# A change to a kernel

A Trainium2 kernel in raw Bass. Each change is traced through the code before it is run; then its result is given, and at the end why.

## The inputs

From the reference program:

~~~python
D_MODEL = 1024
BATCH = 1
SEQ = 256
DEPTH = 1
PLE_DIM = 256
EPS = 1e-6
SSD_HEADS = 16
SSD_HEAD_DIM = 64
SSD_INNER = SSD_HEADS * SSD_HEAD_DIM
SSD_GROUPS = 2
SSD_STATE = 64
SSD_CONV = 4
SSD_CHUNK = 128
SSD_CONV_CH = SSD_INNER + 2 * SSD_GROUPS * SSD_STATE
ATT_HEADS = 16
ATT_HEAD_DIM = 64
ATT_INNER = ATT_HEADS * ATT_HEAD_DIM
MOBA_BLOCK = 256
MOBA_TOPK = 3
MOBA_QCHUNK = 16
ROPE_THETA = 10000.0
IN_SPLITS = (SSD_INNER, SSD_CONV_CH, SSD_HEADS, ATT_INNER, ATT_INNER, ATT_INNER, D_MODEL, D_MODEL)
IN_WIDTH = 7440
N_GROUPS = 4
EXPERTS_PER_GROUP = 8
TOPK_IN_GROUP = 2
D_EXPERT = 256
HY_WIDTH = 512
HY_ORDER = 2
SHORT_CONV = 3
FILTER_EMB = 33
FILTER_HIDDEN = 64
DECAY_TARGET = 1e-2
FAST_DECAY = 0.3
SLOW_DECAY = 1.5
MIN_DECAY = math.log(DECAY_TARGET) / SLOW_DECAY
MAX_DECAY = math.log(DECAY_TARGET) / FAST_DECAY
MLA_HEADS = 8
QK_NOPE = 64
QK_ROPE = 32
QK_DIM = QK_NOPE + QK_ROPE
V_DIM = 64
Q_LORA = 384
KV_LORA = 256
ATTN_WIDTH = MLA_HEADS * V_DIM
def setup_inputs(seed=0):
    out = dict(first_inputs(seed))
    for name, value in second_inputs(seed + 1).items():
        if name != "x":
            out[name + "_2"] = value
    return out
def setup_inputs(seed=0):
    import zlib
    import numpy as np
    out = dict(_drawn_inputs(seed))
    spreads = {}
    factors = {'b_router_group': 8.0,
     'b_router_expert': 3.567,
     'ple_norm_w': 6.897,
     'g_norm_2': 8.0,
     'b_gate_2': 8.0,
     'b_short_2': 8.0,
     'b_f1_2': 8.0,
     'freq_1_2': 8.0,
     'b_f2_2': 8.0,
     'freq_2_2': 8.0,
     'hy_bias_2': 3.079,
     'g_cq_2': 64.0,
     'g_ckv_2': 64.0,
     'g_qn_2': 64.0,
     'g_kn_2': 64.0}
    for name, (base, spread) in spreads.items():
        noise = np.random.default_rng([zlib.crc32(name.encode()), seed]).standard_normal(out[name].shape)
        drawn = base * np.exp(spread * noise) if base else spread * noise
        out[name] = __import__('jax').numpy.asarray(drawn.astype(out[name].dtype))
    for name, factor in factors.items():
        out[name] = (out[name] * factor).astype(out[name].dtype)
    return out
~~~

## The kernel

This version passes the check below. Parts that the changes do not touch are left out, as marked.

~~~python
import math
from collections import deque
from contextlib import ExitStack, nullcontext
import numpy as np
import concourse.bass as bass
from concourse import mybir
F32 = mybir.dt.float32
F32R = mybir.dt.float32r
I32 = mybir.dt.int32
U32 = mybir.dt.uint32
ALU = mybir.AluOpType
ACT = mybir.ActivationFunctionType
AX = mybir.AxisListType
L = 256
D = 1024
# ... lines 16 to 20 left out
CAP = 32
# ... lines 22 to 33 left out
def constants():
# ... lines 35 to 41 left out
    one["iota"] = np.tile(np.arange(float(CAP)), (128, 1))
    half = np.arange(32, dtype=np.float32)
# ... lines 44 to 60 left out
    lo, hi = math.log(1e-2) / 1.5, math.log(1e-2) / 0.3
# ... lines 62 to 77 left out
        self.sem, self.n, self.value, self.passed = sem, 0, {}, {}
    def mark(self, *events, by=1):
        self.n += by
        for event in events:
            self.value[event] = self.n
        return by
    def after(self, e, event):
        return 1 if isinstance(e, Counting) else self.value[event]
    def wait_ge(self, e, *events):
        if isinstance(e, Counting):
            return
        v = max([self.value[event] for event in events], default=self.n)
        if self.passed.get(e.engine, 0) < v:
            self.passed[e.engine] = v
            e.wait_ge(self.sem, v)
# ... lines 93 to 104 left out
class Ring:
    def __init__(self, e, banks, where):
        self.e, self.banks, self.where = e, banks, where
        self.of, self.i, self.held = range(8), 0, {}
    def take(self, name, drainer, at=None):
        if at is None:
            at = self.of[self.i % len(self.of)]
            self.i += 1
        if at in self.held:
            signal, event = self.held[at]
            signal.wait_ge(self.e, event)
        self.held[at] = (drainer, name)
        self.where[name] = at
        return self.banks[at]
# ... lines 119 to 126 left out
def program(nc, A, out):
    ctx = ExitStack()
    with ctx:
        signal = lambda name: Signal(ctx.enter_context(nc.semaphore(name)))
        sb = lambda name, shape, dt=F32: ctx.enter_context(nc.sbuf_tensor(name, shape, dt))
        mm, ac, ve, po = signal("s_mm"), signal("s_ac"), signal("s_ve"), signal("s_po")
        hi, lo = signal("s_hi"), signal("s_lo")
# ... lines 134 to 153 left out
        X = sb("X", [128, 2, D])
        c1 = sb("c1", [128, sum(n for _, n in CONSTS + CONSTS1)])
        C = {}
# ... lines 157 to 173 left out
        where = {}
        pb = lambda name: banks[where[name]]
        banks_fb = lambda i: banks[where["fallback"][i]]
        ident = C["ident"]
        anw, mnw, snw, gw, sums = (sm(8) for _ in range(5))
# ... lines 179 to 192 left out
        mark = spos[0]
        ang, rn, rr, cosv, sinv = (sm(2, 32) for _ in range(5))
        dt, e1, u1, m1, dA, d1, r1 = (sm(2, 16) for _ in range(7))
# ... lines 196 to 199 left out
        lg = sm(2, 36)
        mark, spos[0] = spos[0], mark
# ... lines 202 to 207 left out
        cs, flag = sm(16), sm(1, dt=I32)
        rg, rg_turned, rf2 = sm(2), sm(2), sm(2)
        most, any_ = sm(1), sm(1)
        hs8 = [sm(2, 8), sm(2, 8)]
        mh8, nhq = sm(2, 8), sm(2, 8)
        wr = sb("wr", [128, 8, 36])
        WR = tuple(x[:, 0:288].rearrange("p (c n) -> p c n", c=8) for x in HD_)
# ... lines 215 to 230 left out
        OT, MT = (tuple(arena_r[:, o:o + 2048].rearrange("p (c l) -> p c l", c=8) for o in (hi_at, 0))
# ... lines 232 to 237 left out
        iota, hyb = C["iota"], rt_[0:1, 1024:2048]
        XNh, XNl = (x.rearrange("p c l -> p (c l)").rearrange("p (t d) -> p t d", t=2) for x in HT)
        lgT = sg_[0:36, 0:256]
        XG = [x.rearrange("p (c e) -> p c e", c=8) for x in (X.rearrange("p t d -> p (t d)"), arena[:, 6144:8192])]
        P = [cv_r[:, o:o + 512].rearrange("p (t e l) -> p t e l", t=2, e=8) for o in (0, 512)]
# ... lines 243 to 246 left out
        sel, slot, over = (HDf[1][:, o:o + 64].rearrange("p (t e) -> p t e", t=2) for o in (1088, 1152, 1216))
# ... lines 248 to 279 left out
        KK = arena[:, 15168:16704].rearrange("p (t d) -> p t d", t=2)
# ... lines 281 to 304 left out
        w_in, wso, wao, wo, w2, wpl, wpg, wuq, wukv, whn, wa2, wo2 = (m2(n) for n in (
# ... lines 306 to 309 left out
        tiles, chunk_at, last_in = [], {}, {}
# ... lines 311 to 350 left out
        ring, buffer_of, held_before, held_last = deque(), {}, {}, {}
# ... lines 352 to 374 left out
        def tile_parts(k):
            c, n = tiles[k]["shape"]
            return tuple(x[:, tiles[k]["slot"], 0:c * n].rearrange("p (c n) -> p c n", c=c) for x in (WH, WL))
        def tile_flat(k):
            c, n = tiles[k]["shape"]
            s = tiles[k]["slot"]
# ... lines 381 to 391 left out
                    before = tiles[self.k]["before"]
# ... lines 393 to 416 left out
        def tensor(e):
            ring = Ring(e, banks, where)
            todo = Steps()
            def mul(o, l, r, start=True, stop=True):
                return e.matmul(o, l, r, start=start, stop=stop, skip_group_check=True)
            def mul3(o, l, r, start, stop):
                mul(o, l[0], r[0], start, False)
                mul(o, l[1], r[0], False, False)
                return mul(o, l[0], r[1], False, stop)
            def turn(o, i):
                k = i.shape[0]
                return e.transpose(o, i, ident[0:k, 0:k])
            def gemm_chunk(name, key, c, o, lhs, ready, turned=False):
                k, j, last = chunk_at[key][c]
# ... lines 431 to 450 left out
            def channels(key, names, n, ready, drainers, within=None):
                o = [ring.take(name, by) for name, by in zip(names, drainers)]
                for c in range(8):
                    k, j, last = chunk_at[key][c]
                    lo.wait_ge(e, k)
# ... lines 456 to 468 left out
            def transposed(name, src, kc, turned=False, rows="(p c)", ready=None):
                for j in range(0, kc, 2):
# ... lines 471 to 480 left out
                    ins.then_inc(mm.sem, mm.mark((name, "T", j)))
# ... lines 482 to 488 left out
            turn(ring.take("colp", ve)[:, 0:114], rows[0:114, :]).then_inc(mm.sem, mm.mark("colp"))
# ... lines 490 to 496 left out
            turn(o[:, 16:32], dtT[:, 128:256]).then_inc(mm.sem, mm.mark("dt"))
# ... lines 498 to 508 left out
            turn(o[:, 0:128], XBC[:, 8, 0:128]).then_inc(mm.sem, mm.mark("bn"))
# ... lines 510 to 514 left out
            mul(o[:, 32:48], one, dA[:, 0, :]).then_inc(mm.sem, mm.mark("cum"))
            gemm(("v", 0), ("v", 0), HT, "n1", (ve, ac), [where[("xs", t, 0)] for t in range(2)])
            for n, src in (("q", Q), ("k", K)):
                ve.wait_ge(e, (n, 0), (n, 1))
                for j0 in range(0, 8, 2):
# ... lines 520 to 524 left out
                    ins.then_inc(mm.sem, mm.mark((n + "T", j0)))
# ... lines 526 to 535 left out
            for g, by in enumerate((ve, ac)):
                o = ring.take(("pv", g), by)
                mul(o[:, :], BN, XE[:, g * 512:g * 512 + 512]).then_inc(mm.sem, mm.mark(("pv", g)))
# ... lines 539 to 558 left out
            def values(h):
# ... lines 560 to 567 left out
                mul(held_o[1][:, hc:hc + 64], pv[:, 256:384], V[:, 1, h * 64:h * 64 + 64], False, True).then_inc(
# ... lines 569 to 590 left out
            def attended_T(js):
                for j in js:
# ... lines 593 to 598 left out
                    ins.then_inc(mm.sem, mm.mark(("oT", "T", j)))
            def states(t, g):
# ... lines 601 to 605 left out
                if t == 1:
# ... lines 607 to 609 left out
                    mul(o[:, :], XBC[g * 64:g * 64 + 64, 9, 128:256], PV[g * 64:g * 64 + 64, :]).then_inc(
                        mm.sem, mm.mark(("yi", g)))
            def halves_T(name, src, half, ready):
                ve.wait_ge(e, ready)
                for j in (4 * half, 4 * half + 2):
                    o = ring.take((name, "T", j), ve)
                    for c in (j, j + 1):
                        for t in range(2):
                            o_ = (c - j) * 256 + t * 128
                            ins = turn(o[:, o_:o_ + 128], src[:, t, c * 128:c * 128 + 128])
                    ins.then_inc(mm.sem, mm.mark((name, "T", j)))
            ring.of, ring.i = range(6), 0
# ... lines 622 to 633 left out
            ring.of = range(8)
# ... lines 635 to 638 left out
            gemm(("wso", 0), ("wso", 0), HT, "yT", (ve, ve))
            def gemm_around(key, lhs, ready, at, between):
                o = [ring.take((key, t), ve) for t in range(2)]
                for c in range(8):
                    gemm_chunk(key, key, c, o, lhs, ready)
                    if c == at:
# ... lines 645 to 661 stand in the diff
            ring.of, ring.i = [i for i in [*apart, where["lg"]] if i not in acc], 0
            o = ring.take("lgT", ve)
            ac.wait_ge(e, "lg")
            for t in range(2):
                ins = turn(o[:, t * 36:t * 36 + 36], lgT[:, t * 128:t * 128 + 128])
            ins.then_inc(mm.sem, mm.mark("lgT"))
            for i in range(4):
                mul(held_acc[i][:, :], ident, X[:, i // 2, 512 * (i % 2):512 * (i % 2) + 512], True, False).then_inc(
                    mm.sem, mm.mark("x acc"))
            o = ring.take("rank", ve)
            ve.wait_ge(e, "sel")
            mul(o[:, 0:32], C["tri"], sel[:, 0, :])
# ... lines 674 to 691 stand in the diff
                o = ring.take(("pt", q), ve)
                for t in range(2):
                    turn(o[:, t * 128:t * 128 + 128], pv[t])
                ve.wait_ge(e, "comb")
                for t in range(2):
                    ins = mul(o[:, 256:260], pv[t], comb[:, t, 4 * q:4 * q + 4], t == 0, t == 1)
# ... lines 698 to 700 left out
                i = buffer_of[name]
                d_expert[i].wait_ge(e, name)
                return held[i].rearrange("p (c n) -> p c n", c=chunks)
            def first(q, m):
# ... lines 705 to 714 stand in the diff
                                  held_tile((m, q, g), 8)[:, c, :], c == 0, c == 7)
                ins.then_inc(mm.sem, mm.mark((m, q)))
            def hidden_T(q):
                o = ring.take(("hid", q), ve)
                ve.wait_ge(e, ("gu", q))
                for c in range(2):
                    ins = turn(o[:, c * 128:c * 128 + 128], HG[q % 2][:, c:c + 255:2])
                ins.then_inc(mm.sem, mm.mark(("hid", q)))
            def down(q):
                o = [ring.take(("yb", q, h), ve, at=yb[h]) for h in range(2)]
                ve.wait_ge(e, ("hid", q))
                for h in range(2):
                    for c in range(2):
                        for g in range(4):
                            ins = mul(o[h][CAP * g:CAP * g + CAP, :], HGT[q % 2][:, c, CAP * g:CAP * g + CAP],
                                      held_tile(("down", q, g), 2)[:, c, 512 * h:512 * h + 512], c == 0, c == 1)
                    ins.then_inc(mm.sem, mm.mark(("down", q, h), *([("down", q)] if h else [])))
            def scatter(q):
                ve.wait_ge(e, ("pt", q))
                for h in range(2):
                    ve.wait_ge(e, ("yb", q, h))
                    for t in range(2):
                        for y in (YH, YL):
                            ins = mul(held_acc[2 * t + h][:, :], PTt[q % 4][:, t * 128:t * 128 + 128],
                                      y[:, 512 * h:512 * h + 512], False, q == 7 and y is YL)
                    ins.then_inc(mm.sem, mm.mark(("sc", q, h)))
            def filter_layer(n, wgt, src):
                o = ring.take(("fh", n), ve)
                mul(o[0:64, 0:256], wgt, src).then_inc(mm.sem, mm.mark(("fh", n)))
# ... lines 744 to 771 left out
            def overflow():
                where["fallback"] = tuple(ring.of)
                fb = [banks[i] for i in ring.of]
                ve.wait_ge(e, "flag")
                with e.If(e.value_load(flag[0:1, :], min_val=0, max_val=1) > 0):
                    e.wait_ge(ac.sem, ac.after(e, ("px", 1, 1)))
                    e.wait_ge(ve.sem, ve.after(e, ("px", 1, 0)))
                    for c in range(8):
                        if c >= 2:
                            e.wait_ge(fac.sem, fac.after(e, ("T", c - 2)))
                        for i, x in enumerate(XNs):
                            for t in range(2):
                                ins = turn(fb[c % 2][:, i * 256 + t * 128:i * 256 + t * 128 + 128],
                                           x[:, t, slice(c, c + 127 * 8 + 1, 8)])
                        ins.then_inc(fmm.sem, fmm.mark(("T", c)))
                    e.wait_ge(fac.sem, fac.after(e, ("T", 7)))
                    for x in range(32):
# ... lines 789 to 791 left out
                        for j in range(2):
                            for f in range(2):
                                for c in range(8):
                                    for p_ in range(2):
                                        ins = mul(fb[j][:, 256 * f:256 * f + 256], FGU[j][:, c, f:f + 255:2],
# ... lines 797 to 799 left out
                        for t in range(2):
                            for h in range(2):
                                for c in range(2):
                                    ins = mul(fb[h][:, :], FHID[:, c, t * 128:t * 128 + 128],
                                              FD[:, c, 512 * h:512 * h + 512], c == 0, c == 1)
                            ins.then_inc(fmm.sem, fmm.mark(("down", x, t)))
# ... lines 806 to 818 stand in the diff
                slots(q)
# ... lines 820 to 825 stand in the diff
                if q == 1:
                    d_late.wait_ge(e, "in")
                    o = ring.take("col2", ve)
                    turn(o[0:64, 0:4], rows2[:, :])
                    turn(o[:, 4:22], rows3[:, :]).then_inc(mm.sem, mm.mark("col2"))
# ... lines 831 to 842 left out
                if q == 1:
                    d_c2.wait_ge(e, "in")
                    d_filt.wait_ge(e, "in")
                    filter_layer(0, f1[:, :], C["zT"][0:33, :])
# ... lines 847 to 864 left out
            def gate_rows(t, chunks):
                for c in chunks:
                    k, j, last = chunk_at[("wpg", 1)][c]
                    lo.wait_ge(e, k)
# ... lines 869 to 873 left out
            def rows_of(j, t):
# ... lines 875 to 878 left out
                if t:
                    ins.then_inc(mm.sem, mm.mark(("ng", "T", j)))
# ... lines 881 to 1039 left out
        def scalar(e):
# ... lines 1041 to 1046 left out
                    if tiles[k]["before"] is not None:
                        mm.wait_ge(e, ("tile", tiles[k]["before"]))
                    elif k >= dense_again:
                        i = held_split + 2 * emptied.index(tiles[k]["slot"])
# ... lines 1051 to 1058 left out
            def high(name, dst, kc, w=None, after=None, first=0):
                if after:
                    mm.wait_ge(e, after)
                for j in range(first, kc, 2):
                    m = min(2, kc - j)
                    mm.wait_ge(e, (name, "T", j))
                    h_ = dst[0][:, j:j + m, :]
                    ps = pb((name, "T", j))[:, 0:m * 256].rearrange("p (c l) -> p c l", c=m)
                    if w is None:
                        e.activation(h_, ps, ACT.Copy).then_inc(ac.sem, ac.mark((name, "hi", j)))
# ... lines 1069 to 1072 left out
            def drain(name, dst, f, n=512, by=None):
                for t in range(2):
                    mm.wait_ge(e, (name, t))
                    scale = 1.0 if by is None else by[:, t:t + 1]
                    e.activation(dst[:, t, :], pb((name, t))[:, 0:n], f, scale=scale).then_inc(ac.sem, ac.mark((name, t)))
            def drain_t(name, dst):
                mm.wait_ge(e, name)
                e.activation(dst, pb(name)[:, 0:dst.shape[1]], ACT.Copy).then_inc(ac.sem, ac.mark(name))
            def filled(name, c):
# ... lines 1082 to 1086 left out
                if name == ("z", 0):
                    drain(name, Z[:, :, 0:512], ACT.Copy)
                elif name == ("z", 1):
                    drain(name, Z[:, :, 512:1024], ACT.Copy)
                elif name[0] == "g":
                    mm.wait_ge(e, ("s", 15))
                    drain(name, (GS, GA)[i // 2][:, :, 512 * (i % 2):512 * (i % 2) + 512], ACT.Copy)
                elif name == "cq":
                    ve.wait_ge(e, ("ks", 7), "rg")
                    drain(name, CQ, ACT.Copy, 384, rg)
                elif name == "ck":
                    ve.wait_ge(e, ("z", 1))
                    drain(name, CK, ACT.Copy, 288, rg)
# ... lines 1100 to 1133 left out
            for i, gs in enumerate(((0, 1, 2, 3), (4, 5, 6, 7), (9, 8))):
                weights(chunk_at[("cx", i)][0][0] + 1)
                weights(used(("cx", i)))
                if i == 2:
                    mm.wait_ge(e, "dtT")
                    e.activation(dtT, pb("dtT")[0:16, 0:256], ACT.Copy).then_inc(ac.sem, ac.mark("dtT"))
# ... lines 1140 to 1150 left out
            ve.wait_ge(e, "e1")
            e.activation(e1, e1, ACT.Exp).then_inc(ac.sem, ac.mark("e1"))
# ... lines 1153 to 1166 left out
            for n, dst in (("qT", QT), ("kT", KT)):
                for j0 in (2, 6):
                    mm.wait_ge(e, (n, j0))
                    e.activation(dst[:, j0:j0 + 2, :], pb((n, j0))[:, :].rearrange("p (j l) -> p j l", j=2),
                                 ACT.Copy).then_inc(ac.sem, ac.mark((n, j0)))
# ... lines 1172 to 1176 left out
            e.activation(CB[:, 1:4:2, :], pb(("cb", 1))[:, 0:256].rearrange("p (i l) -> p i l", i=2),
                         ACT.Copy).then_inc(ac.sem, ac.mark(("cb", 1)))
            mm.wait_ge(e, ("pv", 1))
            e.activation(PV[64:128, :], pb(("pv", 1))[64:128, :], ACT.Copy).then_inc(ac.sem, ac.mark(("pv", 1)))
            weights(used(("v", 1)))
            d_wr.wait_ge(e, "in")
            e.activation(WR[0][:, :, :], wr[:, :, :], ACT.Copy).then_inc(ac.sem, ac.mark("wr"))
# ... lines 1184 to 1205 left out
            for k in range(5):
# ... lines 1207 to 1215 left out
                if k in (1, 2):
                    high("oT", OT, 4 * k, after=("pv1", 15), first=4 * k - 4)
# ... lines 1218 to 1233 left out
            high("yT", HT, 8, snw, after=(("g", 3), 1))
# ... lines 1235 to 1237 left out
            high("mT", MT, 4, after=(("wao", 1), 1))
            weights(used(("wso", 1)))
            high("mT", MT, 8, first=4)
            weights(used_before(("wo", 0), 4))
# ... lines 1242 to 1248 stand in the diff
            mm.wait_ge(e, "lg")
            e.activation(lgT, pb("lg")[0:36, 0:256], ACT.Copy).then_inc(ac.sem, ac.mark("lg"))
            po.wait_ge(e, ("rs", "nm"))
            for t in range(2):
                e.activation(XNh[:, t, :], X[:, t, :], ACT.Copy, scale=ss[:, t:t + 1]).then_inc(
                    ac.sem, ac.mark(("xh", t), "xh"))
# ... lines 1255 to 1257 left out
                    ac.sem, ac.mark("ge"))
            ve.wait_ge(e, "w1")
            e.activation(w1[:, :, 1:2], w1[:, :, 1:2], ACT.Exp).then_inc(ac.sem, ac.mark("w1"))
            def gather(q, j):
# ... lines 1262 to 1272 stand in the diff
                        e.wait_ge(fmm.sem, fmm.after(e, ("T", c)))
                        for i in range(2):
                            ins = e.activation(FT[i][:, c, :], banks_fb(c % 2)[:, i * 256:i * 256 + 256], ACT.Copy,
                                               scale=mnw[:, c:c + 1])
                        ins.then_inc(fac.sem, fac.mark(("T", c)))
# ... lines 1278 to 1287 left out
            def spectrum(c):
                _, _, o_, _ = SPECTRA[c]
                mm.wait_ge(e, ("ks", c - 1))
                e.activation((KI, KR)[c // 4][:, 0, o_ * 512:o_ * 512 + 512], pb(("ks", c - 1))[:, :], ACT.Copy).then_inc(
                    ac.sem, ac.mark(("ks", c - 1)))
# ... lines 1293 to 1298 stand in the diff
                if q == 0:
                    cst2, flat = A["cst2"], lambda n: A[n].rearrange("a k n -> (a k) n")
                    for cut in (slice(0, 1024), slice(2112, cst2.shape[1])):
# ... lines 1302 to 1309 left out
                if q == 7:
                    for i in range(2):
                        mm.wait_ge(e, ("px", i, 1))
                        e.activation(PX[1][:, 512 * i:512 * i + 512], pb(("px", i, 1))[:, :], ACT.Copy).then_inc(
# ... lines 1314 to 1317 left out
                for h in range(2):
                    mm.wait_ge(e, ("down", q, h))
                    sl = slice(512 * h, 512 * h + 512)
                    e.activation(YH[:, sl], pb(("yb", q, h))[:, :], ACT.Copy, scale=cs[:, q:q + 1]).then_inc(
# ... lines 1322 to 1325 left out
                if q == 1:
                    mm.wait_ge(e, "pT")
                    e.activation(PT_, pb("pT")[:, :].rearrange("p (c l) -> p c l", c=2), ACT.Copy).then_inc(
# ... lines 1329 to 1333 left out
            for i in range(2):
                mm.wait_ge(e, ("sc", 7, i))
                e.activation(X[:, 0, 512 * i:512 * i + 512], pb(("acc", i))[:, :], ACT.Copy).then_inc(
# ... lines 1337 to 1340 left out
            e.activation(XN[:, 0, :], X[:, 0, :], ACT.Square, accum_out=ss[:, 0:1]).then_inc(ac.sem, ac.mark(("sq", "np")))
# ... lines 1342 to 1345 left out
            def gate(i, t):
# ... lines 1347 to 1349 left out
                e.activation(SG[:, t, :], pb((("wpg", i), t))[:, :], ACT.Sigmoid, scale=ss[:, t:t + 1]).then_inc(
# ... lines 1351 to 1375 left out
            def conv_T(i):
                mm.wait_ge(e, ("u", i, 1))
                e.activation(U[:, 1, i, :], pb(("u", i, 1))[:, :], ACT.Copy).then_inc(ac.sem, ac.mark(("u", i, 1)))
# ... lines 1379 to 1383 left out
            mm.wait_ge(e, ("ng", "T", 6))
            for t in range(2):
                e.activation(X[:, t, :], XN[:, t, :], ACT.Copy, scale=norm_of["nf"][:, t:t + 1]).then_inc(
# ... lines 1387 to 1421 left out
            for i in range(2):
# ... lines 1423 to 1425 left out
                e.activation(h8(KK[:, 1, 384 * i:384 * i + 384], 96)[:, :, 0:64], ps[:, :, 0:64], ACT.Copy).then_inc(
                    ac.sem, ac.mark(("kk", i)))
                e.activation(h8(V2[:, 1, 256 * i:256 * i + 256], 64), ps[:, :, 64:128], ACT.Copy).then_inc(
                    ac.sem, ac.mark((("kv", i), 1)))
            mm.wait_ge(e, ("ckT", "T", 0))
# ... lines 1431 to 1456 left out
            def heads(h):
# ... lines 1458 to 1464 left out
                e.activation(KH[:, s, :], pb(("hd", h))[0:96, 256:512], ACT.Copy).then_inc(ac.sem, ac.mark(("hd", h)))
# ... lines 1466 to 1495 left out
        def vector(e):
# ... lines 1497 to 1643 left out
            e.scalar_tensor_tensor(out=e1, in0=m1, scalar=-2.0, in1=dt, op0=ALU.mult, op1=ALU.add).then_inc(
                ve.sem, own("e1"))
            ac.wait_ge(e, "e1")
            e.tensor_scalar(u1, e1, 1.0, None, ALU.add).then_inc(ve.sem, own("u1"))
# ... lines 1648 to 1695 left out
            ac.wait_ge(e, "wr")
            e.tensor_tensor(WR[1][:, :, :], wr[:, :, :], WR[0][:, :, :].bitcast(F32), ALU.subtract).then_inc(
                ve.sem, own("wr"))
# ... lines 1699 to 1711 left out
            def divided(h):
                ac.wait_ge(e, ("e", h))
                for t in range(2):
# ... lines 1715 to 1718 left out
                    e.tensor_tensor(hd(O[:, t, (h - 7) * 64:(h + 1) * 64]), hd(pb(("o", h // 8, t))[:, :]),
                                    rs.unsqueeze(2).to_broadcast([128, 8, 64]), ALU.mult).then_inc(
# ... lines 1721 to 1799 left out
            for i in range(2):
# ... lines 1801 to 1808 left out
                if i == 0:
                    low("yT", HT, 8, snw)
            for i in range(2):
                for t in range(2):
                    cut = slice(512 * i, 512 * i + 512)
# ... lines 1814 to 1820 left out
                if i == 0:
                    weights(used(("wso", 0)))
                    weights(used_before(("wso", 1), 4))
                    low("mT", MT, 4)
            low("mT", MT, 8, first=4)
            weights(used(("wso", 1)))
            weights(used_before(("wo", 0), 4))
            def residual(name, i, event):
                for t in range(2):
# ... lines 1830 to 1836 stand in the diff
            residual(("wo", 1), 1, ("x mix", 1))
            ve.wait_ge(e, ("x mix", 1))
            e.memset(g8, -3.0e38).then_inc(ve.sem, own("g8"))
            norm_sum("nm", X, cv_[:, :])
            low("nm", HT, 8, mnc, first=4)
            rnm = norm_of["nm"]
            def gather_low(t):
                ac.wait_ge(e, ("xh", t))
                e.scalar_tensor_tensor(out=XNl[:, t, :], in0=X[:, t, :], scalar=rnm[:, t:t + 1],
                                       in1=XNh[:, t, :].bitcast(F32), op0=ALU.mult, op1=ALU.subtract).then_inc(
                    ve.sem, ve.mark(("xl", t)))
            po.wait_ge(e, ("rs", "nm"))
# ... lines 1849 to 1854 left out
            for t in range(2):
                e.scalar_tensor_tensor(out=lg[:, t, 4:36], in0=pb("lgT")[:, t * 36 + 4:t * 36 + 36],
                                       scalar=rnm[:, t:t + 1], in1=rb[:, 4:36], op0=ALU.mult, op1=ALU.add).then_inc(
                    ve.sem, ve.mark("lgT", "lg"))
# ... lines 1859 to 1867 left out
            e.tensor_tensor(goh, iota[:, 0:4].unsqueeze(1).to_broadcast([128, 2, 4]),
                            gf[:, :, 0:1].to_broadcast([128, 2, 4]), ALU.is_equal).then_inc(ve.sem, own("goh"))
            ve.wait_ge(e, "goh", "lg")
# ... lines 1871 to 1873 left out
            e.tensor_tensor(by_group(es), by_group(lg[:, :, 4:36]), chosen, ALU.mult).then_inc(ve.sem, own("es"))
# ... lines 1875 to 1887 left out
            for i, o_ in enumerate((o1, o2)):
                e.tensor_tensor(o_, iota[:, 0:8].unsqueeze(1).to_broadcast([128, 2, 8]),
                                ef[:, :, i:i + 1].to_broadcast([128, 2, 8]), ALU.is_equal).then_inc(ve.sem, own("o12"))
            ve.wait_ge(e, "o12")
            e.tensor_tensor(e8, o1, o2, ALU.add).then_inc(ve.sem, own("both"))
            ve.wait_ge(e, "both")
            e.tensor_tensor(by_group(sel), chosen, in_group(e8), ALU.mult).then_inc(ve.sem, own("sel"))
            e.tensor_tensor(ge, g8[:, :, 0:4], gm[:, :, 0:1].to_broadcast([128, 2, 4]), ALU.subtract).then_inc(
                ve.sem, own("ge"))
            e.tensor_tensor(w1[:, :, 1:2], em[:, :, 1:2], em[:, :, 0:1], ALU.subtract).then_inc(ve.sem, own("w1"))
            gather_low(0)
            mm.wait_ge(e, "rank")
            e.tensor_tensor(sel, pb("rank")[:, 0:64].rearrange("p (t e) -> p t e", t=2), sel, ALU.mult).then_inc(
# ... lines 1901 to 1916 stand in the diff
                kv = KF[t][:, i * 512:i * 512 + 512]
                mm.wait_ge(e, ("kf", n))
                d_c2.wait_ge(e, "in")
                e.tensor_tensor(kv, pb(("kf", n))[:, :], C["decay"][:, t * 512:t * 512 + 512], ALU.mult).then_inc(
                    ve.sem, ve.mark(("kf", n)))
                if t == 0 and i % 2 == 0:
                    d_hyb.wait_ge(e, "in")
                    ve.wait_ge(e, ("kf", n))
# ... lines 1925 to 1932 stand in the diff
            ac.wait_ge(e, "ge", "w1")
            e.reciprocal(gs_, gs_).then_inc(ve.sem, own("gs"))
            e.tensor_scalar(w1[:, :, 0:1], w1[:, :, 1:2], 1.0, None, ALU.add).then_inc(ve.sem, own("w1b"))
# ... lines 1936 to 1940 left out
            e.tensor_tensor(w1, w1, gs_.unsqueeze(2).to_broadcast([128, 2, 2]), ALU.mult).then_inc(ve.sem, own("w1e"))
            ve.wait_ge(e, "w1e")
            for i, o_ in enumerate((o1, o2)):
                e.tensor_tensor(o_, o_, w1[:, :, i:i + 1].to_broadcast([128, 2, 8]), ALU.mult).then_inc(
                    ve.sem, own("o12b"))
            ve.wait_ge(e, "o12b")
# ... lines 1947 to 1961 stand in the diff
                    for x in range(32):
                        e.wait_ge(fac.sem, fac.after(e, x))
                        e.tensor_tensor(FHID, FSU, banks_fb(1)[:, :].rearrange("p (f l) -> p f l", f=2), ALU.mult).then_inc(
                            fve.sem, fve.mark(("hid", x)))
                        for t in range(2):
                            e.wait_ge(fmm.sem, fmm.after(e, ("down", x, t)))
                            for h in range(2):
                                av = pb(("acc", 2 * t + h))[:, :]
                                part = sg_[:, 0:512]
                                e.tensor_scalar(part, banks_fb(h)[:, :], over[:, t, x:x + 1], None, ALU.mult).then_inc(
# ... lines 1972 to 1977 left out
                            ins.then_inc(fve.sem, fve.mark(("x", x) if t else ("half", x)))
# ... lines 1979 to 1992 left out
            for q in range(8):
# ... lines 1994 to 1997 left out
                for g in range(4):
                    e.tensor_copy(cs[CAP * g:CAP * g + CAP, q:q + 1],
                                  pb(("pt", q))[CAP * g:CAP * g + CAP, 256 + g:257 + g])
                e.tensor_copy(PTt[q % 4], pb(("pt", q))[:, 0:256]).then_inc(ve.sem, ve.mark(("pt", q)))
# ... lines 2002 to 2007 stand in the diff
                if q in (1, 3):
                    ranks(q // 2 + 2)
                if q == 1:
# ... lines 2011 to 2028 left out
                for h in range(2):
                    sl = slice(512 * h, 512 * h + 512)
                    ac.wait_ge(e, ("yh", q, h))
                    e.scalar_tensor_tensor(out=YL[:, sl], in0=pb(("yb", q, h))[:, :], scalar=cs[:, q:q + 1],
                                           in1=YH[:, sl].bitcast(F32), op0=ALU.mult, op1=ALU.subtract).then_inc(
                        ve.sem, ve.mark(("yb", q, h)))
# ... lines 2035 to 2049 left out
            for i in range(2):
                mm.wait_ge(e, ("sc", 7, i))
                e.tensor_copy(X[:, 1, 512 * i:512 * i + 512], pb(("acc", 2 + i))[:, :]).then_inc(
# ... lines 2053 to 2059 left out
            def gated(i, t):
# ... lines 2061 to 2065 left out
                e.tensor_tensor(X[:, t, cut], X[:, t, cut], SG[:, t, :], ALU.add).then_inc(
# ... lines 2067 to 2078 left out
            for t in range(2):
                e.tensor_tensor(XN[:, t, :], X[:, t, :], fw, ALU.mult).then_inc(ve.sem, ve.mark(("z", t)))
# ... lines 2081 to 2171 left out
            for t in range(2):
                e.tensor_copy(h8(KK[:, t, :], 96)[:, :, 64:96],
                              CK[:, t, 256:288].unsqueeze(1).to_broadcast([128, 8, 32])).then_inc(ve.sem, own("kr"))
            e.memset(mh8, -0.5).then_inc(ve.sem, own("mh8"))
            def head_sums():
                for i in range(2):
                    hsv = hs8[i].rearrange("p t h -> p (t h)")
                    ac.wait_ge(e, ("sqs", i))
                    e.tensor_reduce(hsv, sq.rearrange("p t (h d) -> p (t h) d", d=96), AX.X, ALU.add).then_inc(
# ... lines 2181 to 2189 left out
            def key_norm():
                sv = KK.rearrange("p t (h d) -> p (t h) d", d=96)
# ... lines 2192 to 2453 left out
~~~

## The check

Each version is built for the chip and then run in the instruction-level simulator with its race detector on. The run must end, and the outputs must be finite and agree with the reference within bounds. A version can fail by a data race, a semaphore race, a deadlock, NaN or inf, wrong values, a read of memory that it has not written, or a refusal by the build. The simulator fills memory that was never written with NaN and refuses most reads of bytes that still belong to an earlier tile.

## Change 1, to the kernel above

~~~diff
--- before.py
+++ after.py
@@ -645,17 +645,47 @@
                         between()
             gemm_around(("wso", 1), HT, "yT", 4, lambda: halves_T("mT", MG, 0, ("mg", 0)))
             gemm_around(("wo", 0), MT, "mT", 2, lambda: halves_T("mT", MG, 1, ("mg", 1)))
-            gemm_around(("wo", 1), MT, "mT", 4, lambda: halves_T("nm", X, 0, ("x mix", 0)))
-            o = ring.take("lg", ac)
-            ve.wait_ge(e, "wr")
-            for half in range(2):
+            def last_product():
+                o = [ring.take((("wo", 1), t), ve) for t in range(2)]
+                for t in range(2):
+                    for c in range(8):
+                        k, j, last = chunk_at[("wo", 1)][c]
+                        lo.wait_ge(e, k)
+                        ve.wait_ge(e, ("mT", c))
+                        w = tuple(x[:, j, :] for x in tile_parts(k))
+                        ins = mul3(o[t][:, :], tuple(x[:, c, t * 128:t * 128 + 128] for x in MT), w, c == 0, c == 7)
+                        if c == 7 or t and last:
+                            ins.then_inc(mm.sem, mm.mark(*([(("wo", 1), t)] if c == 7 else []),
+                                                         *([("tile", k)] if t and last else [])))
+                        if (t, c) == (0, 4):
+                            halves_T("nm", X, 0, ("x mix", 0))
+                        if (t, c) == (1, 3):
+                            router(0)
+                        if (t, c) == (1, 6):
+                            right_T(0)
+            def router(half):
+                if half == 0:
+                    ring.take("lg", ac)
+                    ve.wait_ge(e, "wr")
                 for c in range(4 * half, 4 * half + 4):
                     ve.wait_ge(e, ("nm", c))
-                    ins = mul3(o[0:36, 0:256], tuple(x[:, c, :] for x in WR), tuple(x[:, c, :] for x in HT), c == 0,
+                    ins = mul3(pb("lg")[0:36, 0:256], tuple(x[:, c, :] for x in WR), tuple(x[:, c, :] for x in HT), c == 0,
                                c == 7)
-                if half == 0:
-                    halves_T("nm", X, 1, ("x mix", 1))
-            ins.then_inc(mm.sem, mm.mark("lg"))
+                if half:
+                    ins.then_inc(mm.sem, mm.mark("lg"))
+            def right_T(t):
+                ve.wait_ge(e, ("x mix", 1, t))
+                for j in (4, 6):
+                    if t == 0:
+                        ring.take(("nm", "T", j), ve)
+                    for c in (j, j + 1):
+                        o_ = (c - j) * 256 + t * 128
+                        ins = turn(pb(("nm", "T", j))[:, o_:o_ + 128], X[:, t, c * 128:c * 128 + 128])
+                    if t:
+                        ins.then_inc(mm.sem, mm.mark(("nm", "T", j)))
+            last_product()
+            right_T(1)
+            router(1)
             acc = [where[("nm", "T", j)] for j in (0, 2, 4, 6)]
             held_acc = [ring.take(("acc", i), (ac, ac, ve, ve)[i], at=acc[i]) for i in range(4)]
             apart = [(where["lg"] + i) % 8 for i in range(1, 8)]
@@ -674,18 +704,30 @@
             mul(o[:, 32:64], one, sel[:, 0, :], True, False)
             mul(o[:, 32:64], C["tri"], sel[:, 1, :], False, True).then_inc(mm.sem, mm.mark("rank"))
             def gather(q, j):
+                first_e = 0 if q else 4
+                n = 256 - 32 * first_e
                 o = ring.take(("xg", q, j), ve)
                 ve.wait_ge(e, ("P", q))
-                ve.wait_ge(e, ("xl", 0))
-                ve.wait_ge(e, ("xl", 1))
-                ac.wait_ge(e, "xh")
                 for c in (2 * j, 2 * j + 1):
                     for t in range(2):
                         for x in (XNh, XNl):
-                            ins = mul(o[:, (c % 2) * 256:(c % 2) * 256 + 256], x[:, t, slice(c, c + 127 * 8 + 1, 8)],
-                                      P[q % 2][:, t, :, :].rearrange("p e l -> p (e l)"), t == 0 and x is XNh,
+                            ins = mul(o[:, (c % 2) * 256:(c % 2) * 256 + n], x[:, t, slice(c, c + 127 * 8 + 1, 8)],
+                                      P[q % 2][:, t, first_e:, :].rearrange("p e l -> p (e l)"), t == 0 and x is XNh,
                                       t == 1 and x is XNl)
                 ins.then_inc(mm.sem, mm.mark(("xg", q, j)))
+            def gather_first():
+                o = [ring.take(("xb", i), ve) for i in range(2)]
+                ac.wait_ge(e, "xh")
+                ve.wait_ge(e, ("P", "first"))
+                for x, t in ((XNh, 0), (XNh, 1), (XNl, 0), (XNl, 1)):
+                    if x is XNl:
+                        ve.wait_ge(e, ("xl", t))
+                    for c in range(8):
+                        ins = mul(o[c // 4][:, (c % 4) * 128:(c % 4) * 128 + 128], x[:, t, slice(c, c + 127 * 8 + 1, 8)],
+                                  P[0][:, t, 0:4, :].rearrange("p e l -> p (e l)"), x is XNh and t == 0 and c % 4 == 0,
+                                  x is XNl and t == 1)
+                        if x is XNl and t and c % 2:
+                            ins.then_inc(mm.sem, mm.mark(("xf", c // 2)))
             def slots(q):
                 pv = [P[q // 2 % 2].bitcast(F32)[:, t, 4 * (q % 2):4 * (q % 2) + 4, :].rearrange("p e l -> p (e l)")
                       for t in range(2)]
@@ -705,10 +747,12 @@
                 if m == "gate":
                     held_gu[:] = [ring.take(("gu", q), ve)]
                 o_ = 256 * (m == "up")
-                for j in range(4):
+                for j in range(4 if q else 0):
                     ac.wait_ge(e, ("xg", q // 2, j))
                     ve.wait_ge(e, ("xg", q // 2, j))
                 for c in range(8):
+                    if q == 0:
+                        (ac, ve)[c % 2].wait_ge(e, ("xf", c))
                     for g in range(4):
                         l = (4 * (q % 2) + g) * CAP
                         ins = mul(held_gu[0][CAP * g:CAP * g + CAP, o_:o_ + 256], XG[q // 2 % 2][:, c, l:l + CAP],
@@ -806,13 +850,9 @@
                             if t == 0:
                                 e.wait_ge(fve.sem, fve.after(e, ("half", x)))
                     e.wait_ge(fve.sem, fve.after(e, ("x", 31)))
-            for j in range(4):
-                gather(0, j)
-            o = ring.take("over", ve)
-            ve.wait_ge(e, "any")
-            mul(o[0:1, 0:1], any_, C["ones"][:, 0:1]).then_inc(mm.sem, mm.mark("over"))
-            yb = [ring.of[(ring.i + i) % 4] for i in range(2)]
-            ring.of, ring.i = [ring.of[(ring.i + i) % 4] for i in (2, 3)], 0
+            gather_first()
+            yb = [where[("xb", i)] for i in range(2)]
+            ring.of, ring.i = [i for i in ring.of if i not in yb], 0
             for q in range(8):
                 first(q, "gate")
                 first(q, "up")
@@ -820,6 +860,12 @@
                 if q:
                     scatter(q - 1)
                 hidden_T(q)
+                if q == 0:
+                    for j in range(4):
+                        gather(0, j)
+                    o = ring.take("over", ve)
+                    ve.wait_ge(e, "any")
+                    mul(o[0:1, 0:1], any_, C["ones"][:, 0:1]).then_inc(mm.sem, mm.mark("over"))
                 if q < 6:
                     gather(q // 2 + 1, 2 * (q % 2))
                     gather(q // 2 + 1, 2 * (q % 2) + 1)
@@ -1242,7 +1288,7 @@
             high("nm", HT, 4, mnc, after=(("wso", 1), 1))
             weights(used(("wo", 1)))
             mm.wait_ge(e, ("yT", "T", 6))
-            ve.wait_ge(e, ("x mix", 1))
+            ve.wait_ge(e, ("x mix", 1, 0))
             ss = norm_of["nm"]
             e.activation(sg_[:, :], X[:, 0, :], ACT.Square, accum_out=ss[:, 0:1]).then_inc(ac.sem, ac.mark(("sq", "nm")))
             high("nm", HT, 8, mnc, first=4)
@@ -1262,11 +1308,13 @@
                 mm.wait_ge(e, ("xg", q, j))
                 if q >= 2:
                     mm.wait_ge(e, ("up", 2 * q - 3))
-                c = 2 * j
-                e.activation(XG[q % 2][:, c, :], pb(("xg", q, j))[:, 0:256], ACT.Copy, scale=mnw[:, c:c + 1]).then_inc(
+                c, l = 2 * j, 0 if q else 128
+                e.activation(XG[q % 2][:, c, l:], pb(("xg", q, j))[:, 0:256 - l], ACT.Copy, scale=mnw[:, c:c + 1]).then_inc(
                     ac.sem, ac.mark(("xg", q, j)))
-            for j in range(4):
-                gather(0, j)
+            for c in range(0, 8, 2):
+                mm.wait_ge(e, ("xf", c // 2))
+                e.activation(XG[0][:, c, 0:128], pb(("xb", c // 4))[:, (c % 4) * 128:(c % 4) * 128 + 128], ACT.Copy,
+                             scale=mnw[:, c:c + 1]).then_inc(ac.sem, ac.mark(("xf", c)))
             def overflow():
                 with e.If(e.value_load(flag[0:1, :], min_val=0, max_val=1) > 0):
                     for c in range(8):
@@ -1293,6 +1341,9 @@
             for q in range(8):
                 mm.wait_ge(e, ("up", q))
                 e.activation(HG[q % 2], pb(("gu", q))[:, 0:256], ACT.Silu).then_inc(ac.sem, ac.mark(("su", q)))
+                if q == 0:
+                    for j in range(4):
+                        gather(0, j)
                 if q < 6:
                     gather(q // 2 + 1, 2 * (q % 2))
                     gather(q // 2 + 1, 2 * (q % 2) + 1)
@@ -1830,7 +1881,7 @@
                     cut = slice(512 * i, 512 * i + 512)
                     mm.wait_ge(e, (name, t))
                     e.tensor_tensor(X[:, t, cut], pb((name, t))[:, :], X[:, t, cut], ALU.add).then_inc(
-                        ve.sem, ve.mark((name, t), event))
+                        ve.sem, ve.mark((name, t), event, (*event, t)))
             residual(("wo", 0), 0, ("x mix", 0))
             weights(used(("wo", 0)))
             low("nm", HT, 4, mnc)
@@ -1901,16 +1952,17 @@
                 ve.sem, ve.mark("rank"))
             ve.wait_ge(e, "rank")
             e.tensor_scalar(slot, sel, 1.0, None, ALU.subtract).then_inc(ve.sem, own("slot"))
-            def ranks(q):
+            def ranks(q, e0=0, e1=8, event=None):
                 if q >= 2:
                     mm.wait_ge(e, ("xg", q - 2, 3), ("pt", 2 * q - 3))
-                sv = slot[:, :, 8 * q:8 * q + 8].unsqueeze(3).to_broadcast([128, 2, 8, CAP])
-                iv = iota.unsqueeze(1).unsqueeze(1).to_broadcast([128, 2, 8, CAP])
-                e.tensor_tensor(P[q % 2], sv, iv, ALU.is_equal).then_inc(ve.sem, ve.mark(("P", q)))
+                sv = slot[:, :, 8 * q + e0:8 * q + e1].unsqueeze(3).to_broadcast([128, 2, e1 - e0, CAP])
+                iv = iota.unsqueeze(1).unsqueeze(1).to_broadcast([128, 2, e1 - e0, CAP])
+                e.tensor_tensor(P[q % 2][:, :, e0:e1, :], sv, iv, ALU.is_equal).then_inc(
+                    ve.sem, ve.mark(event or ("P", q)))
             def gather(q, j):
-                c = 2 * j + 1
+                c, l = 2 * j + 1, 0 if q else 128
                 ac.wait_ge(e, ("xg", q, j))
-                e.tensor_scalar(XG[q % 2][:, c, :], pb(("xg", q, j))[:, 256:512], mnw[:, c:c + 1], None,
+                e.tensor_scalar(XG[q % 2][:, c, l:], pb(("xg", q, j))[:, 256:512 - l], mnw[:, c:c + 1], None,
                                 ALU.mult).then_inc(ve.sem, ve.mark(("xg", q, j)))
             def kernels(n):
                 t, i = n // 4, n % 4
@@ -1925,8 +1977,14 @@
                     e.tensor_tensor(kv[0:1, :], kv[0:1, :], hyb[:, i * 256:i * 256 + 512], ALU.add).then_inc(
                         ve.sem, ve.mark(("kh", n)))
             ve.wait_ge(e, "slot")
-            ranks(0)
+            ranks(0, 0, 4, ("P", "first"))
             gather_low(1)
+            for c in range(1, 8, 2):
+                ac.wait_ge(e, ("xf", c - 1))
+                e.tensor_scalar(XG[0][:, c, 0:128], pb(("xb", c // 4))[:, (c % 4) * 128:(c % 4) * 128 + 128],
+                                mnw[:, c:c + 1], None, ALU.mult).then_inc(
+                    ve.sem, ve.mark(("xf", c), *([("xb", c // 4)] if c % 4 == 3 else [])))
+            ranks(0, 4, 8)
             e.tensor_reduce(most, sel, AX.XY, ALU.max).then_inc(ve.sem, own("most"))
             ve.wait_ge(e, "most")
             e.tensor_scalar(any_, most, CAP + 0.5, None, ALU.is_gt).then_inc(ve.sem, own("any"))
@@ -1947,15 +2005,9 @@
             e.tensor_tensor(o1, o1, o2, ALU.add).then_inc(ve.sem, own("o1c"))
             ve.wait_ge(e, "o1c")
             e.tensor_tensor(by_group(comb), chosen, in_group(o1), ALU.mult).then_inc(ve.sem, own("comb"))
-            for j in range(4):
-                gather(0, j)
+            ranks(1)
             ve.wait_ge(e, "comb")
             e.scalar_tensor_tensor(out=over, in0=sel, scalar=CAP + 0.5, in1=comb, op0=ALU.is_gt, op1=ALU.mult)
-            mm.wait_ge(e, "over")
-            e.tensor_scalar(any_[0:1, :], pb("over")[0:1, 0:1], 1.0, None, ALU.min).then_inc(ve.sem, own("over"))
-            ve.wait_ge(e, "over")
-            e.tensor_copy(flag[0:1, :], any_[0:1, :]).then_inc(ve.sem, own("flag"))
-            ranks(1)
             def overflow():
                 with e.If(e.value_load(flag[0:1, :], min_val=0, max_val=1) > 0):
                     e.wait_ge(mm.sem, mm.after(e, ("sc", 6, 1)))
@@ -2002,6 +2054,13 @@
                 mm.wait_ge(e, ("hid", q))
                 e.tensor_copy(HGT[q % 2], pb(("hid", q))[:, 0:256].rearrange("p (c l) -> p c l", c=2)).then_inc(
                     ve.sem, ve.mark(("hid", q)))
+                if q == 0:
+                    for j in range(4):
+                        gather(0, j)
+                    mm.wait_ge(e, "over")
+                    e.tensor_scalar(any_[0:1, :], pb("over")[0:1, 0:1], 1.0, None, ALU.min).then_inc(ve.sem, own("over"))
+                    ve.wait_ge(e, "over")
+                    e.tensor_copy(flag[0:1, :], any_[0:1, :]).then_inc(ve.sem, own("flag"))
                 if q < 6:
                     gather(q // 2 + 1, 2 * (q % 2))
                     gather(q // 2 + 1, 2 * (q % 2) + 1)
~~~

### Trace

**1. The hunks in order.**
- Tensor, `wo 1`: `last_product`, `router` and `right_T` replace the old gemm and router loop. Touches ring banks `(("wo",1),t)`, `lg`, `("nm","T",j)` and the event `("x mix",1,t)`.
- Tensor `gather`: `q == 0` covers experts 4 to 7 only, and the `xl`/`xh` waits are removed. New `gather_first` uses banks `("xb",0/1)` and mm events `("xf",0..3)`.
- `first`: for `q == 0` it waits `("xf", c)` on ac or ve.
- `gather_first()` is called, `yb` and `ring.of` are redefined.
- `gather(0,j)` and the `over` matmul move into `q == 0`.
- Scalar: the Square waits `("x mix",1,0)`.
- Scalar: new drains of `xb` at even `c`, and `XG[0][:, c, 128:]` for `q == 0`.
- Scalar: `gather(0,j)` moves into the loop.
- Vector `residual`: extra event `(*event, t)`.
- Vector `ranks` gains `e0`, `e1`; `gather` gains `l`.
- Vector: new drains of `xb` at odd `c`, then `ranks(0,4,8)`.
- Vector: `ranks(1)` moves up; `gather(0,j)`, `over` and `flag` move into the loop.

**2. Bank rotation up to `acc`.** `ring.of` is `range(8)`. With n as the index of the first take:
- `("wo",1)` takes n, n+1; `("nm","T",0)` and `("nm","T",2)` take n+2, n+3.
- `lg` takes n+4; `("nm","T",4)` and `("nm","T",6)` take n+5, n+6.

The old code took the same seven in the same order. So `acc` = n+2, n+3, n+5, n+6, and `ring.of` = [n+7, n, n+1, n+4], named A, B, C, D. The `first_mm` of each open group falls in its own bank, so `router(0)` and the `o[1]` group leave each other's bits alone.

**3. Can `last_product` block on itself?** At t=0 it needs every `("wo",1)` tile through `lo.wait_ge(e, k)`, and tiles are released only at t=1.
- Scalar reaches `weights(used(("wo", 1)))` after `high("nm", HT, 4, ...)`, which waits `("nm","T",0)` and `("nm","T",2)`. Those are marked at (0,4).
- If chunks 0 to 4 are split by `weights(used(("wo", 0)))`, the product reaches (0,4). The old hook stood at `c == 4` too.
- `weights`, `used` and the slot assignment are left out, so whether `used(("wo",1))` needs a `("wo",1)` tile mark before `("nm","hi",4)` is not visible.
- `router(0)` at (1,3) waits `("nm", 0..3)` from `low("nm", HT, 4, mnc)`, which precedes the second `residual` and depends only on (0,4).
- `right_T(0)` at (1,6) waits `("x mix",1,0)`. Vector marks it after mm `(("wo",1),0)`, set at (0,7).
- `right_T(1)` follows the mark `(("wo",1),1)` at (1,7).

No printed line closes a cycle here.

**4. Earlier Square on scalar.** It reads `X[:, 0, :]`. The second half is written under `("x mix",1,0)`, and the first half earlier on the same counter. Vector's t=1 add writes `X[:, 1, 512:]`, which is disjoint. `right_T(0)` reads columns 512 to 1023 of t=0 under the same event.

**5. `gather_first` accumulation.** `lgT` takes A, `rank` takes B, `xb0` takes C, `xb1` takes D. D waits ac `lg`.
- Start is set only at c=0 and c=4, the first matmul in each bank. The Trainium skill, page "PSUM — Partial Sum Buffer", gives this idiom: later groups on disjoint columns find their bits clear and overwrite.
- Columns are (c%4)·128, 128 wide, from 4 experts × CAP 32.
- `P[0][:, t, 0:4, :]` is written by `ranks(0, 0, 4, ("P","first"))`, `XNh` under `xh`, `XNl` under `("xl", t)`.

The values are sound, and the removed waits in `gather` are covered since `gather_first` runs earlier on the same engine.

**6. The last pass of `gather_first` against the scalar drain.** The mark is `if x is XNl and t and c % 2: ins.then_inc(mm.sem, mm.mark(("xf", c // 2)))`. With the mm count at v before the pass:

| c | bank | columns | mark |
|---|---|---|---|
| 0 | C | 0:128 | none |
| 1 | C | 128:256 | `("xf",0)` = v+1 |
| 2 | C | 256:384 | none |
| 3 | C | 384:512 | `("xf",1)` = v+2 |
| 4, 5 | D | 0:256 | `("xf",2)` = v+3 |
| 6, 7 | D | 256:512 | `("xf",3)` = v+4 |

Scalar at c=0 runs `mm.wait_ge(e, ("xf", c // 2))`, which is v+1, and reads `pb(("xb", 0))[:, 0:128]`. Is the tensor engine finished with bank C at v+1? It is not: the matmuls c=2 and c=3 come after that increment and carry no wait on ac, since the only wait in the pass is `ve.wait_ge(e, ("xl", t))` before c=0. Both write all 128 partitions of bank C while the activation may read all 128 partitions of bank C. The same holds at c=4: scalar waits v+3 and reads bank D while c=6 and c=7 write it. The same skill page states that two engines on one bank and quadrant collide even on disjoint columns, and that PSUM is to be guarded by bank, not by address. Nothing orders these pairs, so this is a PSUM bank conflict.

**7. Scalar against vector in the same banks.** Vector at c=1 waits ac `("xf",0)` and reads C[128:256]. Scalar at c=2 waits only mm `("xf",1)` and reads C[256:384], with no wait on ve. The page counts read against read as a collision, so this pair is unordered as well, and again c=5 against c=6 in D. Vector c=1 inherits only v+1, so it is also unordered against the writes c=2 and c=3. In the old `gather`, the mm mark came after all writes to the bank and each bank had one scalar read followed by one vector read, which left no such overlap.

**8. Remaining banks.** `yb` = [C, D], and `ring.of` = [A, B].
- `down(0)` takes C and D after ve `("xb",0)` and `("xb",1)`, marked at c=3 and c=7. Each follows ac c=2 or c=6, so all four reads precede the reuse.
- At q=0 the takes `gu`, `pt`, `hid`, four `xg`, `over` and `("xg",1,0..1)` alternate between A and B. From `hid` on, each waits on a vector drain that stands in the same order in the printed vector loop.
- `any_` is read by the `over` matmul before vector overwrites `any_[0:1, :]` under mm `over`.

**9. `XG[0]` and `P`.** `XG[0]` aliases `X`, element c·256+l.
- Scalar c=0 writes X[t=0, 0:128]; `gather_low(0)` read it earlier, and `("xl",1)` precedes v+1. The `x acc` matmuls precede v+1 on the mm counter.
- `first(0)` reads columns 0:128 under `("xf", c)`. `first(1)` reads 128:256 under `("xg",0,j)`, written from PSUM 0:128 and 256:384, which match n=128.
- `ranks(0,4,8)` writes experts 4 to 7 of `P[0]`, disjoint from the part `gather_first` reads. `slots(0)` waits `comb`, though after its `turn` calls; those read experts 0 to 3, already covered by `("P","first")`.

**10. Weighing.** Values and shapes hold, and no deadlock follows from the printed lines, with the weight staging of step 3 unseen. The lack of ordering in steps 6 and 7 exists on every schedule. The first such pair is the scalar read of `("xb",0)[:, 0:128]` after v+1 against matmuls c=2 and c=3 into the same bank. The forecast is a data race by PSUM bank conflict in `gather_first`.

Verdict before the run: it fails with a data race (chance of passing: 25 in 100).

### Result

The version failed with a data race.

~~~text
PsumBankConflict: PSUM bank conflict (core 0): Activation READ(pb5) and the earlier PE WRITE(pb5) both use PSUM bank 5, partitions 0-31, and nothing orders them: the earlier instruction is PE instruction #1524 and engine Activation is only synchronized with PE instructions through #1522.
Prior Instruction I-1756 :  PE Matmult out=[dt.float32@pb5_set+384:[[512, 128], [1, 128]]] in=[dt.float32r@cv_o_set+256:[[1024, 128], [1, 128]], dt.float32r@HTl_set+1027:[[2048, 128], [8, 128]]] start_tensor_calc=False stop_tensor_calc=True tile_size=(128, 128) tile_position=(0, 0)  update:S[s_mm]++1
Current Instruction I-7157 : ACT Activation wait:S[s_mm]>=161 out=[dt.float32@X_set:[[2048, 128], [1, 128]]] in=[dt.float32@pb5_set:[[512, 128], [1, 128]], 0, dt.float32@small_set+8:[[1376, 128], [1, 1]], 0] func=ActivationFunctionType.Copy  update:S[s_ac]++1
~~~

## Why change 1 failed

Another version passed the same check. Against the failing version:

~~~diff
--- before.py
+++ after.py
@@ -716,7 +716,7 @@
                                       t == 1 and x is XNl)
                 ins.then_inc(mm.sem, mm.mark(("xg", q, j)))
             def gather_first():
-                o = [ring.take(("xb", i), ve) for i in range(2)]
+                o = [ring.take(("xb", i), (ac, ve)[i]) for i in range(2)]
                 ac.wait_ge(e, "xh")
                 ve.wait_ge(e, ("P", "first"))
                 for x, t in ((XNh, 0), (XNh, 1), (XNl, 0), (XNl, 1)):
@@ -726,8 +726,8 @@
                         ins = mul(o[c // 4][:, (c % 4) * 128:(c % 4) * 128 + 128], x[:, t, slice(c, c + 127 * 8 + 1, 8)],
                                   P[0][:, t, 0:4, :].rearrange("p e l -> p (e l)"), x is XNh and t == 0 and c % 4 == 0,
                                   x is XNl and t == 1)
-                        if x is XNl and t and c % 2:
-                            ins.then_inc(mm.sem, mm.mark(("xf", c // 2)))
+                        if x is XNl and t and c % 4 == 3:
+                            ins.then_inc(mm.sem, mm.mark(("xb", c // 4)))
             def slots(q):
                 pv = [P[q // 2 % 2].bitcast(F32)[:, t, 4 * (q % 2):4 * (q % 2) + 4, :].rearrange("p e l -> p (e l)")
                       for t in range(2)]
@@ -752,7 +752,7 @@
                     ve.wait_ge(e, ("xg", q // 2, j))
                 for c in range(8):
                     if q == 0:
-                        (ac, ve)[c % 2].wait_ge(e, ("xf", c))
+                        (ac, ve)[c // 4].wait_ge(e, ("xf", c))
                     for g in range(4):
                         l = (4 * (q % 2) + g) * CAP
                         ins = mul(held_gu[0][CAP * g:CAP * g + CAP, o_:o_ + 256], XG[q // 2 % 2][:, c, l:l + CAP],
@@ -1311,10 +1311,10 @@
                 c, l = 2 * j, 0 if q else 128
                 e.activation(XG[q % 2][:, c, l:], pb(("xg", q, j))[:, 0:256 - l], ACT.Copy, scale=mnw[:, c:c + 1]).then_inc(
                     ac.sem, ac.mark(("xg", q, j)))
-            for c in range(0, 8, 2):
-                mm.wait_ge(e, ("xf", c // 2))
-                e.activation(XG[0][:, c, 0:128], pb(("xb", c // 4))[:, (c % 4) * 128:(c % 4) * 128 + 128], ACT.Copy,
-                             scale=mnw[:, c:c + 1]).then_inc(ac.sem, ac.mark(("xf", c)))
+            mm.wait_ge(e, ("xb", 0))
+            for c in range(4):
+                e.activation(XG[0][:, c, 0:128], pb(("xb", 0))[:, c * 128:c * 128 + 128], ACT.Copy,
+                             scale=mnw[:, c:c + 1]).then_inc(ac.sem, ac.mark(("xf", c), ("xb", 0)))
             def overflow():
                 with e.If(e.value_load(flag[0:1, :], min_val=0, max_val=1) > 0):
                     for c in range(8):
@@ -1979,11 +1979,10 @@
             ve.wait_ge(e, "slot")
             ranks(0, 0, 4, ("P", "first"))
             gather_low(1)
-            for c in range(1, 8, 2):
-                ac.wait_ge(e, ("xf", c - 1))
-                e.tensor_scalar(XG[0][:, c, 0:128], pb(("xb", c // 4))[:, (c % 4) * 128:(c % 4) * 128 + 128],
-                                mnw[:, c:c + 1], None, ALU.mult).then_inc(
-                    ve.sem, ve.mark(("xf", c), *([("xb", c // 4)] if c % 4 == 3 else [])))
+            mm.wait_ge(e, ("xb", 1))
+            for c in range(4, 8):
+                e.tensor_scalar(XG[0][:, c, 0:128], pb(("xb", 1))[:, c * 128 - 512:c * 128 - 384], mnw[:, c:c + 1], None,
+                                ALU.mult).then_inc(ve.sem, ve.mark(("xf", c), ("xb", 1)))
             ranks(0, 4, 8)
             e.tensor_reduce(most, sel, AX.XY, ALU.max).then_inc(ve.sem, own("most"))
             ve.wait_ge(e, "most")
~~~

In the last pass of `gather_first`, `if x is XNl and t and c % 2` marks `("xf", 0)` after the matmul c=1, while c=2 and c=3 still write bank `("xb", 0)`. The scalar drain at c=0 waits only for `("xf", c // 2)`, printed as `S[s_mm]>=161`, and reads columns 0:128 of pb5. The message agrees: Activation is synchronized through PE #1522, and #1524, two matmuls later, writes `pb5_set+384` and increments `s_mm`, which fits c=3.

The columns are disjoint. The deciding rule comes from the Trainium skill, "PSUM — Partial Sum Buffer", and the message applies it: two engines on one bank and quadrant collide at any address, reads against reads included. On a chip an overlap raises a collision error and the reader can get wrong data, so the harm is real.

The repair cures the fault. `c % 4 == 3` marks `("xb", c // 4)` after each bank's last write, and each drain waits for it. Scalar alone reads `("xb", 0)` and vector alone reads `("xb", 1)`, so the unordered scalar and vector reads, which the message does not report, are gone as well. The drainers `(ac, ve)[i]` and the waits `(ac, ve)[c // 4]` follow that split.

The trace in hindsight. Step 6 decided it: the scalar read at v+1 against matmuls c=2 and c=3 in bank C. The message names c=3, with v+1 = 161 and C = bank 5. Step 7's second fault, scalar c=2 against vector c=1 in one bank, was not reported and is absent from the passing version.

Step 3 rested on the left-out `weights` and `used`; the passing version keeps `last_product` unchanged and ends in the simulator, which settles that doubt for the check. Step 2 took the old bank order from the partly left-out `gemm_chunk` path, step 8 took the vector order from a partly left-out loop, and step 9 did not see who else reads `X`.

To carry over. When several accumulation groups are packed into one PSUM bank and drained piecewise, check that each drain is ordered, directly or through another engine's wait, after the last matmul into that bank and quadrant (for example by an increment on it or on a later matmul), or that the tensor engine's next write to the bank and quadrant is ordered after the drain, and that two draining engines are either ordered or given separate banks or quadrants.
